# A change to a kernel

A Trainium2 kernel in raw Bass. Each change is traced through the code before it is run; then its result is given, and at the end why.

## The inputs

From the reference program:

~~~python
D_MODEL = 1024
BATCH = 1
SEQ = 512
DEPTH = 2
N_MIXERS = 2
NORM_EPS = 1e-6
GDN_K_HEADS = 8
GDN_V_HEADS = 16
GDN_HEAD_K = 128
GDN_HEAD_V = 128
GDN_CONV = 4
GDN_CHUNK = 64
GDN_QK = GDN_K_HEADS * GDN_HEAD_K
GDN_V = GDN_V_HEADS * GDN_HEAD_V
GDN_CONV_DIM = 2 * GDN_QK + GDN_V
GDN_PROJ = GDN_CONV_DIM + GDN_V + 2 * GDN_V_HEADS
SC_WIDTH = 2 * D_MODEL
SC_CONV = 3
SC_PROJ = 4 * SC_WIDTH
N_GDN_LAYERS = (DEPTH + 1) // 2
N_SC_LAYERS = DEPTH // 2
DEPTH_2 = 1
NSA_WIDTH = D_MODEL // 2
POOL_WIDTH = D_MODEL // 4
SGU_WIDTH = D_MODEL // 4
MIX_WIDTH = NSA_WIDTH + POOL_WIDTH + SGU_WIDTH
NSA_HEADS = 8
NSA_KV_GROUPS = 2
HEADS_PER_GROUP = NSA_HEADS // NSA_KV_GROUPS
HEAD_DIM = NSA_WIDTH // NSA_HEADS
KV_WIDTH = NSA_KV_GROUPS * HEAD_DIM
GATE_WIDTH = NSA_HEADS * 3
CMP_STRIDE = 16
CMP_LEN = 2 * CMP_STRIDE
CMP_HIDDEN = 2 * HEAD_DIM
SEL_BLOCK = 64
SEL_TOPK = 16
N_LOCAL_SEL = 2
SEL_RATIO = SEL_BLOCK // CMP_STRIDE
SEL_AGG = (1.0, 2.0, 2.0, 2.0, 1.0)
WINDOW = 512
def setup_inputs(seed=0):
    out = dict(first_inputs(seed))
    for name, value in second_inputs(seed + 1).items():
        if name != "x":
            out[name + "_2"] = value
    return out
def setup_inputs(seed=0):
    import zlib
    import numpy as np
    out = dict(_drawn_inputs(seed))
    spreads = {}
    factors = {'rel_bias_2': 3.515,
     'cmp_pos_2': 3.424,
     'cmp_b1_2': 41.045,
     'cmp_b2_2': 24.021,
     'sgu_norm_g_2': 2.728,
     'sgu_norm_b_2': 44.515,
     'conv_b_2': 8.0}
    for name, (base, spread) in spreads.items():
        noise = np.random.default_rng([zlib.crc32(name.encode()), seed]).standard_normal(out[name].shape)
        drawn = base * np.exp(spread * noise) if base else spread * noise
        out[name] = __import__('jax').numpy.asarray(drawn.astype(out[name].dtype))
    for name, factor in factors.items():
        out[name] = (out[name] * factor).astype(out[name].dtype)
    return out
~~~

## The kernel

This version passes the check below. Parts that the changes do not touch are left out, as marked.

~~~python
import itertools
import numpy as np
import concourse.bass as bass
from concourse import mybir
from contextlib import ExitStack
S = 512
D = 1024
P = 128
KD = D // P
NT = S // P
EPS = 1e-6
NEG = -1.0e30
KH, VH = 8, 16
# ... lines 14 to 30 left out
SLOT = 2048
def shape_constants():
    i = np.arange(P)
    row, col = i[:, None], i[None, :]
    parts = [np.eye(P), row <= col, np.where(row <= col, 0.0, NEG)]
# ... lines 36 to 56 left out
        self.eng, self.sem, self.base, self.n = eng, sem, 0, 0
    def did(self, ins):
        ins.then_inc(self.sem, 1)
        self.n += 1
        return self.now()
# ... lines 62 to 67 left out
        self.base, self.n = self.start + i * per, 0
    def leave(self, times):
        assert self.n == self.per, (self.sem, self.n)
        self.base, self.n = self.start + times * self.per, 0
def build(nc, x, pre_norm_w, post_norm_w, gdn_w_in, gdn_conv_w, gdn_A_log, gdn_dt_bias, gdn_norm_w, gdn_w_out,
# ... lines 73 to 80 left out
    with ctx:
# ... lines 82 to 87 left out
        xT = sb("xT", P, KD, S)[:, :].rearrange("p (k s) -> p k s", k=KD)
        ring = sb("ring", P, 2, SLOT)[:, :].rearrange("p (r w) -> p r w", r=2)
        w_hi, w_lo = [sbr(n, 2 * SLOT).rearrange("p (r w) -> p r w", r=2) for n in ("w_hi", "w_lo")]
        h_hi, h_lo = [sbr(n, KD * S).rearrange("p (k s) -> p k s", k=KD) for n in ("h_hi", "h_lo")]
# ... lines 92 to 98 left out
        rs = sb("rs", P, S)
        sq = sb("sq", P, 2, S)[:, :].rearrange("p (r s) -> p r s", r=2)
# ... lines 101 to 104 left out
        ones = masks[:, 10, :]
        ARENA = 24160
        arena = sb("arena", P, ARENA)
        psum = [ctx.enter_context(nc.psum_tensor(f"bank{n}", [P, S], F32)) for n in range(8)]
# ... lines 109 to 123 left out
        PRE = [lambda k: cols[:, 4, k:k + 1], lambda k: cols[:, 4, 8 + k:9 + k],
               lambda k: cols[:, 4, 32 + k:33 + k], lambda k: cols[:, 4, 48 + k:49 + k], lambda k: cols[:, 4, 72 + k:73 + k]]
        POST = [lambda k: cols[:, 4, 16 + k:17 + k], lambda k: cols[:, 4, 24 + k:25 + k],
# ... lines 127 to 136 left out
        h_hi_ready = sem("h_hi_ready")
        ws_ready, ws_hi_ready = sem("ws_ready"), sem("ws_hi_ready")
        chunk_done = sem("chunk_done")
        act_out, dve_out = sem("act_out"), sem("dve_out")
        square_ready = sem("square_ready")
        square_used = sem("square_used")
        rms_ready = sem("rms_ready")
        h_ready = sem("h_ready")
        x_ready = sem("x_ready")
# ... lines 146 to 197 left out
        def conv_of(g, n):
            dst = (q_of[g % 2] + k_of[g % 2])[n] if n < 4 else v_of[g % 2][:, n - 4, :]
# ... lines 200 to 211 left out
        y_T, _ = cut(VH * S, KD, S)
# ... lines 213 to 426 left out
        last_rows, _ = cut(NT * D, NT, D)
        row_sums, row_factors = small[:, 20:24], small[:, 24:28]
        x_bank = lambda n: psum[(0, 2)[n % 2]][:, :]
        y_bank = lambda n: psum[(1, 3, 6)[n % 3]][:, :]
# ... lines 431 to 436 stand in the diff
            (0, 0, gdn_conv_w[0].rearrange("t (c p) -> (t c) p", p=P), 128),
            (1, 0, sc_conv_w[0].rearrange("t (c p) -> (t c) p", p=P), 48),
            (1, 48, pool_scale_2[0].rearrange("(c p) -> c p", p=P), 2),
# ... lines 440 to 458 left out
        def _(sp):
            st = {"n": 0}
            def slot_free(n):
                if n < 2:
                    return
                last = plan[n - 2]
                if last["kind"] == "split":
                    sp.wait_ge(split_ready, last["splits"])
                elif last["kind"] == "raw":
                    sp.wait_ge(chunk_done, last["read"])
                else:
                    sp.wait_ge(hid_done, 1 + (last["kind"] == "cmp1"))
# ... lines 471 to 480 left out
            wide = lambda n: (lambda r: r[:, 0:n * KD].rearrange("p (k c) -> p k c", k=KD))
# ... lines 482 to 614 left out
        def _(pe):
# ... lines 616 to 624 left out
            def take_bank(at):
# ... lines 626 to 628 left out
                if st["chunk"] >= 4:
                    pe.wait_ge(*taken(st["chunk"] - 4))
# ... lines 631 to 635 left out
            def chunk(weights, kt, rhs, n_rhs, first=True, last=True):
# ... lines 637 to 639 left out
                if last:
                    mm.then_inc(chunk_done, 1)
                return mm
            def product3(o, a_hi, a_lo, b_hi, b_lo, release=False, tiles=range(KD), tile_wait=None):
                for k in tiles:
                    if tile_wait is not None:
                        tile_wait(k)
                    pe.matmul(o, a_hi(k), b_hi(k), start=(k == tiles[0]), stop=False)
                    pe.matmul(o, a_hi(k), b_lo(k), start=False, stop=False)
                    mm = pe.matmul(o, a_lo(k), b_hi(k), start=False, stop=(k == tiles[-1]))
                    if release and k < KD - 1:
                        mm.then_inc(tile_used, 1)
                return mm
            def chunk3(slot, c, at=None, release=False, tiles=range(KD), tile_wait=None):
                b = take_bank(at)
                product3(psum[b][:, :], lambda k: w_hi[:, slot, k * 256 + c:k * 256 + c + P],
                         lambda k: w_lo[:, slot, k * 256 + c:k * 256 + c + P],
                         lambda k: h_hi[:, k, :], lambda k: h_lo[:, k, :], release, tiles, tile_wait).then_inc(chunk_done, 1)
            def rows3(t, w, n, c=0):
                b = take_bank(None)
                tok_t = slice(t * P, (t + 1) * P)
                product3(psum[b][:, 0:n], lambda k: h_hi[:, k, tok_t], lambda k: h_lo[:, k, tok_t],
                         lambda k: w[0](k)[:, c:c + n], lambda k: w[1](k)[:, c:c + n]).then_inc(chunk_done, 1)
            def norm_sum():
# ... lines 664 to 686 stand in the diff
                    if k:
                        half_tile(slab1, later, k - 1)
                    pe.wait_ge(h_ready, parts + k + 1)
                    low_products(slab, first, k)
                for n in range(KD - 1, 2 * KD):
                    half_tile(slab1, later, n)
                    if n == KD + 3:
                        norm_sum()
            def half_tile(slab, banks, n):
                k, side = n // 2, n % 2
                b, w = banks[side], slice(k * 256 + P * side, k * 256 + P * side + P)
                pe.matmul(psum[b][:, :], w_hi[:, slab, w], h_hi[:, k, :], start=(k == 0), stop=False)
                pe.matmul(psum[b][:, :], w_hi[:, slab, w], h_lo[:, k, :], start=False, stop=False)
# ... lines 700 to 710 stand in the diff
                    mm = pe.matmul(psum[b][:, :], w_hi[:, slab, w], h_lo[:, k, :], start=False, stop=(k == KD - 1))
                    if k == KD - 1:
                        mm.then_inc(chunk_done, 1)
            def out_tile(tiles, a, pair, k, sides=(0, 1)):
                kt, last = min(KD, tiles - KD * a), (tiles - 1) // KD
                if k == 0 and sides[0] == 0:
                    st["slab"] = next_slab()
                    if a == 0 and pair < 2:
                        for n in range(st["chunk"] - 4 - 2 * pair, st["chunk"] - 2 * pair):
# ... lines 720 to 724 left out
                for side in sides:
# ... lines 726 to 729 left out
                    if k == kt - 1:
                        mm.then_inc(chunk_done, 1)
                if pair == 3 and a < last and k < kt - 1:
                    mm.then_inc(tile_used, 1)
                if k == kt - 1:
                    st["chunk"] += len(sides)
            def wide_out(tiles, summed=True):
                passes = (tiles + KD - 1) // KD
                for a in range(passes):
                    for pair in range(4):
                        for sides in ((0,), (1,)) if (a, pair) == (passes - 1, 3) else ((0, 1),):
# ... lines 741 to 747 stand in the diff
            pe.wait_ge(ident_in, 32)
            pe.transpose(psum[0][:, S - P:S - P + 16], par_rows[0:16, 4, :], ident[0:16, 0:16]).then_inc(turned, 1)
            pe.wait_ge(turned_used, 1)
# ... lines 751 to 758 left out
            def first_pair():
                slab = plan[0]["pair"]
                st["n"] += 1
                banks = [take_bank(None) for _ in range(2)]
# ... lines 763 to 767 left out
                for k in range(KD):
                    pe.wait_ge(h_ready, k + 1)
# ... lines 770 to 775 left out
                for n in range(2):
                    for k in range(KD):
                        mm = pe.matmul(psum[banks[n]][:, :], part(w_lo, n, k), h_hi[:, k, :], start=False, stop=(k == KD - 1))
                    mm.then_inc(chunk_done, 1)
# ... lines 780 to 783 left out
            def token_logits():
                pe.wait_ge(ws_ready, 1)
                product3(psum[4][0:32, :], lambda k: ws_hi[:, k, :], lambda k: ws_lo[:, k, :],
                         lambda k: h_hi[:, k, :], lambda k: h_lo[:, k, :]).then_inc(ba_done, 1)
# ... lines 788 to 803 left out
            def project(n, tiles):
                for k in tiles:
# ... lines 806 to 813 left out
                    if k == KD - 1:
                        mm.then_inc(chunk_done, 1)
# ... lines 816 to 853 left out
            for g in range(GROUPS):
# ... lines 855 to 919 left out
                for lv in range(DEEP):
# ... lines 921 to 930 left out
                    def factor(h, ts):
# ... lines 932 to 1015 left out
            for pair in range(4):
# ... lines 1017 to 1021 left out
                for sides in ((0,), (1,)) if pair == 3 else ((0, 1),):
                    for k in range(KD):
# ... lines 1024 to 1035 stand in the diff
                    if n % 2 == 0:
                        pe.wait_ge(split_ready, plan[SC0]["splits"] + 4 * i + 4 + n // 2)
                    chunk3(n // 2 % 2, P * (n % 2), at=(sc_out_count + 8 * i + n + 5, n % 4), release=last and n == 7)
            for i in passes(pe, SC // 256 - 2):
                sc_chunks(i)
            sc_chunks(SC // 256 - 2, last=True)
            st["chunk"] += 56
            st["n"] += 28
            wide_out(SC // P)
            slab = lambda pos, c: (lambda k: ring[:, pos, k * 256 + c:k * 256 + c + P])
# ... lines 1046 to 1062 left out
            def pool_product(c):
                for f in range(2):
                    r = slice(64 * f, 64 * f + 64)
# ... lines 1066 to 1068 left out
            pe.wait_ge(*taken(plan[MIX0 - 1]["end"] - 1))
            for qi in range(NT):
                for h in range(ATT_H):
# ... lines 1072 to 1081 stand in the diff
            wide_rows()
            for h in range(4):
                mm = pe.transpose(psum[5][:, h * P:(h + 1) * P], spatial_rows[:, h, :], ident)
# ... lines 1085 to 1091 left out
            product3(psum[b][0:24, :], lambda k: ws_hi[:, k, 0:24], lambda k: ws_lo[:, k, 0:24],
                     lambda k: h_hi[:, k, :], lambda k: h_lo[:, k, :]).then_inc(chunk_done, 1)
# ... lines 1094 to 1128 left out
            def value_rows(t):
                if t >= 2:
                    pe.wait_ge(act_out, v_rows_out + t - 2)
                b = 6 + t % 2
                tok_t = slice(t * P, (t + 1) * P)
                product3(psum[b][:, 0:256], lambda k: h_hi[:, k, tok_t], lambda k: h_lo[:, k, tok_t],
                         wide3(v_slab)[0], wide3(v_slab)[1]).then_inc(chunk_done, 1)
# ... lines 1136 to 1176 left out
            def pair_values(s, u):
# ... lines 1178 to 1181 left out
                if pair == 0:
                    pe.wait_ge(act_out, v_rows_out + NT - 1)
# ... lines 1184 to 1226 left out
            def mix_proj(c):
                if c < 4:
# ... lines 1229 to 1231 left out
                    mix_part(c, range(0, 4)).then_inc(chunk_done, 1)
# ... lines 1233 to 1247 left out
            for n in range(4):
                pos = next_slab()
                for side in range(2):
# ... lines 1251 to 1257 stand in the diff
            chunk3(Q0["pair"], P)
            for n in range(3):
                pair3()
            def mem_values(t):
                if t == 0:
                    st["slab"] = next_slab()
                pos = st["slab"]
                chunk(lambda k: mem_T[:, k, t * P:(t + 1) * P], KD, lambda k: ring[:, pos, k * 256:k * 256 + 256], 256)
# ... lines 1266 to 1268 left out
            for n in range(len(mem_units) + 3):
# ... lines 1270 to 1288 left out
                if m >= 0 and m % 4 == 3:
# ... lines 1290 to 1292 left out
                    for c in range(2):
                        chunk(lambda t: mem_v[:, t, HD * h + P * c:HD * h + P * c + P], MT, lambda t: mem_probT[:, 2 * (h % 2) + t, :], S)
            mem_slab = next_slab()
            chunk3(mem_slab, 0, tile_wait=lambda k: pe.wait_ge(*taken(head_chunk[k])))
# ... lines 1297 to 1305 stand in the diff
                    pe.wait_ge(split_ready, plan[FF1 + 2 + v]["splits"] + 2 * jj)
                    for s in range(2):
                        chunk3(v, P * s, at=(up_out_count + 4 * jj + 2 * v + s + 1, (FF0 + 2 * v + s) % 4), release=last and v + s == 2)
            for jj in passes(pe, FK // 2 - 2):
                up_chunks(jj)
            up_chunks(FK // 2 - 2, last=True)
# ... lines 1312 to 1318 stand in the diff
                for j in range(4):
                    mm = pe.transpose(x_bank(n)[:, j * P:(j + 1) * P], xT[:, 4 * (n // NT) + j, n % NT * P:(n % NT + 1) * P], ident)
                mm.then_inc(x_back_done, 1)
# ... lines 1322 to 1332 left out
            pe.wait_ge(square_used, base + KD - 1)
            for t in range(NT):
                pe.matmul(psum[5][:, t:t + 1], rs[:, t * P:(t + 1) * P], ones[:, 0:1], start=True, stop=True)
            pe.wait_ge(square_ready, base + KD)
# ... lines 1337 to 1343 left out
        def _(act):
# ... lines 1345 to 1348 left out
            def split_hi(n, arrived=None, used=None, split=None):
# ... lines 1350 to 1354 left out
                if used is not None:
                    act.wait_ge(chunk_done, used)
                act.activation(w_hi[:, plan[n]["pair"], :], ring[:, n % 2, :], ACT.Copy).then_inc(w_hi_ready, 1)
            def split_hi_half(n):
                act.wait_ge(slot_in[n % 2], plan[n]["arrived"])
                act.wait_ge(chunk_done, plan[n - 2]["end"] - 1)
                act.activation(side_of(w_hi[:, plan[n]["pair"], :], 0), side_of(ring[:, n % 2, :], 0), ACT.Copy).then_inc(w_hi_ready, 1)
            def inverse_rms(bank, out_, scale, done, tmp=None):
                own.did(act.activation(out_, bank, ACT.Ln, bias=eps, scale=scale))
# ... lines 1364 to 1370 stand in the diff
            def post_norm(layer, early=None, y_T=y_T, beside=lambda k: None, ahead=lambda pair: None, wide=False):
                for k in range(KD):
                    n = st["chunk"]
                    bank = psum[k if wide else n % 4][:, :]
                    if k % 2 == 0:
                        ahead(k // 2)
                    if k == KD - 2 and early is not None:
                        split_hi(early)
# ... lines 1379 to 1390 stand in the diff
                act.activation(h_hi[:, k, :], source, ACT.Copy).then_inc(out_hi, 1)
            def next_tiles(first, a, tiles, source, ready):
                for k in range(min(KD, tiles - KD * a)):
# ... lines 1394 to 1396 left out
                    else:
                        act.wait_ge(chunk_done, plan[first + 4 * a - 1]["end"])
                    out_high(k, source[:, KD * a + k, :], ready, KD * a + k + 1)
            def first_tiles(first, tiles, source, ready):
                for k in tiles:
                    if k < KD - 1:
                        st["used"] += 1
                        act.wait_ge(tile_used, st["used"])
                    else:
# ... lines 1406 to 1414 stand in the diff
                act.wait_ge(sum_done, st["layer"])
                inverse_rms(psum[7][:, :], rs[:, :], 1.0 / D, rms_ready)
            for m, row, src, n in sorted(par[:9], key=lambda p: p[0] != 4):
# ... lines 1418 to 1420 left out
            for t in range(NT):
                if t < NT - 1:
                    act.wait_ge(x_in[t], 16)
                    act.activation(x_scaled_rows[:, t, :], x_rows[:, t, :], ACT.Square, accum_out=ssq[:, 0, t:t + 1]).then_inc(x_summed, 1)
# ... lines 1425 to 1427 left out
                act.activation(ssq[:, 1, t:t + 1], ssq[:, 1, t:t + 1], ACT.Exp, scale=-0.5).then_inc(x_rstd, 1)
            split_hi(0)
            act.wait_ge(turned_used, 1)
            for k in range(KD):
                act.wait_ge(x_turned, k + 1)
                act.activation(h_hi[:, k, :], psum[k][:, :], ACT.Copy, scale=PRE[0](k)).then_inc(h_hi_ready, 1)
# ... lines 1434 to 1467 left out
            def silu(g, n):
                dst = (q_of[g % 2] + k_of[g % 2])[n] if n < 4 else v_of[g % 2][:, n - 4, :]
                act.wait_ge(conv_done, 8 * g + n + 1)
                act.activation(dst, dst, ACT.Silu).then_inc(silu_done, 1)
            def projected(g, n):
                c = st["chunk"]
                act.wait_ge(chunk_done, c + 1)
                if n < 8:
                    dst, channel_tile = conv_of(g, n)
                    act.activation(dst, psum[c % 4][:, :], ACT.Copy, scale=GCONV(TAPS - 1, channel_tile)).then_inc(act_out, 1)
                else:
                    if g == 0 and n == 8:
                        act.wait_ge(table_stored, 32)
                    act.activation(z_of(g, n - 8), psum[c % 4][:, :], ACT.Silu).then_inc(act_out, 1)
# ... lines 1482 to 1484 left out
            def table_copy(n):
                act.wait_ge(table_done, n + 1)
                act.activation(table[0:ATT_H, n // 2, 512 * (n % 2):512 * (n % 2) + 512], psum[6 + n % 2][0:ATT_H, :], ACT.Copy,
                               scale=(1.0, -1.0)[n // 2]).then_inc(table_out, 1)
# ... lines 1489 to 1536 left out
            for g in range(GROUPS):
                ahead = g + 1 < GROUPS
                v_T = v_of[g % 2]
                for n in range(4):
                    act.wait_ge(kk_done, 4 * g + n + 1)
                    dst = (kk, kq)[n // 2][:, n % 2, :]
# ... lines 1543 to 1584 left out
                parts = (lambda v: v, lambda v: v.rearrange("p (t b c) -> p t b c", t=NT, b=2)[:, :, :, 0:32],
                         lambda v: v.rearrange("p (t c) -> p t c", t=NT)[:, :, 0:64])
                for lv in range(DEEP):
# ... lines 1588 to 1596 left out
                    for h in range(HG):
# ... lines 1598 to 1601 left out
                        act.activation(parts[lv](level_P(h))[lower_rows], parts[lv](psum[4 + h][:, :])[lower_rows], ACT.Copy,
                                       scale=-1.0).then_inc(p_ready, 1)
# ... lines 1604 to 1819 left out
            def mem_values_out(n):
                c = value_chunk[n]
                act.wait_ge(chunk_done, c + 1)
                act.activation(mem_v[:, n % 2, n // 2 * 256:n // 2 * 256 + 256], psum[c % 4][:, 0:256], ACT.Copy).then_inc(act_out, 1)
# ... lines 1824 to 1826 left out
            for n in range(len(mem_units) + 4):
# ... lines 1828 to 1836 left out
                if 0 <= m < len(mem_units):
                    h, qi = mem_units[m]
                    act.wait_ge(mpT_done, m + 1)
                    if h >= 2:
                        act.wait_ge(chunk_done, head_chunk[2 * h - 3] + 1)
                    act.activation(mem_probT[:, 2 * (h % 2):2 * (h % 2) + 2, qi * P:(qi + 1) * P],
                                   psum[6 + m % 2][:, 0:MEM].rearrange("p (t i) -> p t i", t=MT), ACT.Copy).then_inc(mpT_out, 1)
                if n in head_out_at:
                    for k in (2 * head_out_at[n], 2 * head_out_at[n] + 1):
                        act.wait_ge(chunk_done, head_chunk[k] + 1)
                        act.activation(h_hi[:, k, :], psum[head_chunk[k] % 4][:, :], ACT.Copy).then_inc(out_hi, 1)
# ... lines 1848 to 1880 left out
            for k in range(KD):
                if k in (0, 2):
                    split_hi(FOUT + 10 + k // 2)
                act.wait_ge(chunk_done, st["chunk"] + k + 1)
                square_tile(k, psum[k][:, :])
                if k < KD - 1:
                    act.activation(ff_y[:, k, :], psum[k][:, :], ACT.Copy, scale=POST[4](k)).then_inc(act_out, 1)
# ... lines 1888 to 1894 left out
            act.activation(row_factors, row_factors, ACT.Exp, scale=-0.5).then_inc(rms_ready, 1)
# ... lines 1896 to 1898 left out
        def _(dve):
# ... lines 1900 to 1907 left out
            def split_lo_halves(n):
                half = lambda v, side: side_of(v[:, plan[n]["pair"], :], side)
# ... lines 1910 to 1912 left out
                dve.wait_ge(chunk_done, plan[n - 2]["end"])
# ... lines 1914 to 1916 left out
                dve.tensor_tensor(half(w_lo, 1), raw(1), half(w_hi, 1).bitcast(F32), ALU.subtract).then_inc(split_ready, 1)
            def out_low(k, source, done=out_ready):
                st["hi"] += 1
                dve.wait_ge(out_hi, st["hi"])
                dve.tensor_tensor(h_lo[:, k, :], source, h_hi[:, k, :].bitcast(F32), ALU.subtract).then_inc(done, 1)
            def next_tiles(a, tiles, source):
# ... lines 1923 to 1930 stand in the diff
                    dve.wait_ge(square_ready, base + k + 1)
                    if k == 0:
                        dve.tensor_copy(rs[:, :], sq[:, 0, :]).then_inc(square_used, 1)
                    else:
                        dve.wait_ge(square_used, base + k)
                        dve.tensor_tensor(rs[:, :], rs[:, :], sq[:, k % 2, :], ALU.add).then_inc(square_used, 1)
                    beside(k)
            def post_norm(beside=lambda k: None, between=lambda k: None, ahead=lambda pair: None, second=None):
                layer = st["layer"]
# ... lines 1940 to 1959 stand in the diff
                    added(k)
                    between(k)
                low_part(KD - 1)
                dve.wait_ge(x_squared, 8 * layer + 8)
                for far in (1, 2, 4):
                    for k in range(0, KD, 2 * far):
                        ins = dve.tensor_tensor(y_T[:, k, :], y_T[:, k, :], y_T[:, k + far, :], ALU.add)
                        if far < 4:
                            own.did(ins)
                    if far < 4:
                        own.settle()
# ... lines 1971 to 1977 stand in the diff
                    own.did(dve.tensor_scalar(dst, src, w, None, ALU.mult))
                else:
                    own.did(dve.tensor_scalar(dst, src, w, bias, ALU.mult, ALU.add))
                for s in range(1, taps):
                    own.settle()
                    ins = dve.scalar_tensor_tensor(out=dst[:, s:S], in0=src[:, 0:S - s], scalar=weight(taps - 1 - s),
                                                   in1=dst[:, s:S], op0=ALU.mult, op1=ALU.add)
# ... lines 1985 to 2000 left out
            dve.tensor_tensor_reduce(x_scaled_rows[:, NT - 1, :], x_rows[:, NT - 1, :], x_rows[:, NT - 1, :], 1.0, 0.0,
                                     ALU.mult, ALU.add, ssq[:, 0, NT - 1:NT]).then_inc(x_summed, 1)
# ... lines 2003 to 2005 left out
            for k in range(KD):
                dve.wait_ge(h_hi_ready, k + 1)
                dve.scalar_tensor_tensor(out=h_lo[:, k, :], in0=psum[k][:, :], scalar=PRE[0](k), in1=h_hi[:, k, :].bitcast(F32),
                                         op0=ALU.mult, op1=ALU.subtract).then_inc(h_ready, 1)
# ... lines 2010 to 2040 left out
            def token_columns():
# ... lines 2042 to 2048 left out
                dve.tensor_tensor(tmpA, tmpB, ln_beta, ALU.add).then_inc(tok_act, 1)
# ... lines 2050 to 2054 left out
            def convolved(g, n):
                dst, channel_tile = conv_of(g, n)
                src = psum[n % 4]
                dve.wait_ge(act_out, 12 * g + n + 1)
# ... lines 2059 to 2127 left out
            for g in range(GROUPS):
# ... lines 2129 to 2182 left out
                if ahead:
                    dve.wait_ge(h_ready, 8)
                    convolved(g + 1, 0)
                for c in range(NCH):
# ... lines 2187 to 2206 left out
                    for h in range(HG):
# ... lines 2208 to 2213 left out
                        if c < NCH - 1:
                            dve.scalar_tensor_tensor(out=state[:, h, :], in0=state[:, h, :], scalar=e_end[:, col:col + 1],
                                                     in1=psum[4 + h][:, P:2 * P], op0=ALU.mult, op1=ALU.add).then_inc(state_ready, 1)
                        dve.wait_ge(resid_ready, r0 + h + 1)
                        dve.tensor_tensor(v_T[:, h, i], v_T[:, h, i], psum[4 + h][:, 2 * P:3 * P], ALU.add).then_inc(scan_done, 1)
# ... lines 2219 to 2229 left out
            split_lo(SC0 + 2)
            norm_ready()
            own.did(dve.tensor_tensor(rs_squared, rs[:, :], rs[:, :], ALU.mult))
# ... lines 2233 to 2241 stand in the diff
                of_bank(1, u[1], rs_squared)
                if not first:
                    split_lo(SC0 + 2, plan[SC0 + 2]["splits"] + 4 * i)
                of_bank(2, b[0], rs[:, :])
                of_bank(3, b[1], rs[:, :])
                split_lo(SC0 + 3, plan[SC0 + 3]["splits"] + 4 * i)
                for s in range(2):
# ... lines 2249 to 2254 left out
                    if s == 0 and not last:
                        split_lo(SC0 + 4, plan[SC0 + 4]["splits"] + 4 * i)
                if last:
                    split_lo(SOUT)
                for s in range(2):
                    if last and s == 1:
# ... lines 2261 to 2267 stand in the diff
                if not last:
                    split_lo(SC0 + 5, plan[SC0 + 5]["splits"] + 4 * i)
                for s in range(2):
# ... lines 2271 to 2273 left out
            sc_tiles(0, False, first=True)
# ... lines 2275 to 2290 left out
            def of_bank(c, dst, scale=1.0):
                dve.wait_ge(chunk_done, c + 1)
# ... lines 2293 to 2324 left out
            dve.tensor_reduce(var, sgu_t, AX.X, ALU.add).then_inc(var_ready, 1)
# ... lines 2326 to 2336 left out
            src, dst = pool_x, pool_b
            for shift, r0, c0 in ((1, 0, 0), (2, 64, 0), (4, 0, 1), (8, 64, 1)):
                parts = {(0, 0): [(0, P, 0, 2)], (64, 0): [(64, P, 0, 1), (0, P, 1, 2)], (0, 1): [(0, P, 1, 2)],
# ... lines 2340 to 2344 left out
                src, dst = dst, (pool_a if dst is pool_b else pool_b)
# ... lines 2346 to 2362 left out
            dve.tensor_tensor(sgu_v, sgu_v, sgu_gb[:, 1:2, :].to_broadcast([P, NT, 256]), ALU.add).then_inc(sgu_norm, 1)
# ... lines 2364 to 2514 left out
            def pair_tiles(jj, last, first=False):
                for v in range(2):
                    for s in range(2):
# ... lines 2518 to 2523 left out
                        dve.wait_ge(chunk_done, FF0 + 4 * jj + 2 * v + s + 1)
                        dve.tensor_tensor(ff_raw[:, 2 * v + s, :], psum[(FF0 + 2 * v + s) % 4][:, :], rs[:, :], ALU.mult).then_inc(dve_out, 1)
# ... lines 2526 to 2547 left out
            for q in range(5, 9):
                split_lo(FOUT + q)
# ... lines 2550 to 2562 stand in the diff
                dve.scalar_tensor_tensor(out=piece(out_rows_sb, n), in0=y_bank(n), scalar=row_factors[:, n % NT:n % NT + 1],
                                         in1=piece(last_rows, n), op0=ALU.mult, op1=ALU.add).then_inc(final_dve, 1)
        @block.gpsimd
        def _(pool):
            def split_lo(n):
                pool.wait_ge(w_hi_ready, plan[n]["splits"])
                pool.wait_ge(split_ready, plan[n]["splits"] - 1)
                pool.tensor_tensor(w_lo[:, plan[n]["pair"], :], ring[:, n % 2, :], w_hi[:, plan[n]["pair"], :].bitcast(F32), ALU.subtract)\
# ... lines 2571 to 2578 left out
            pool.wait_ge(h_hi_ready, KD)
# ... lines 2580 to 2590 left out
            pool.wait_ge(chunk_done, plan[SC0 - 1]["end"])
# ... lines 2592 to 2629 left out
~~~

## The check

Each version is built for the chip and then run in the instruction-level simulator with its race detector on. The run must end, and the outputs must be finite and agree with the reference within bounds. A version can fail by a data race, a semaphore race, a deadlock, NaN or inf, wrong values, a read of memory that it has not written, or a refusal by the build. The simulator fills memory that was never written with NaN and refuses most reads of bytes that still belong to an earlier tile.

## Change 1, to the kernel above

~~~diff
--- before.py
+++ after.py
@@ -431,6 +431,13 @@
         piece = lambda rows, n: rows[:, n % NT, 512 * (n // NT):512 * (n // NT) + 512]
         assert all(plan[FF1 + v]["pair"] == v for v in range(2))
         square_sum = y_T[:, 0, :]
+        HALVED = (0, 1, 3)
+        halves, every = [slice(0, S // 2), slice(S // 2, S)], slice(0, S)
+        halved_before = lambda layer: sum(n < layer for n in HALVED)
+        squares_before = lambda layer: 8 * layer + halved_before(layer)
+        roots_before = lambda layer: 2 * layer + halved_before(layer)
+        units_of = lambda layer: ([(0, half) for half in halves] if layer in HALVED else [(0, every)]) + [(k, every) for k in range(1, KD)]
+        units_before = lambda layer: 8 * layer + halved_before(layer)
         rs_squared = sq[:, 0, :]
         rs_col = lambda t: small[:, 13 + t:14 + t]
         par = [
@@ -664,23 +671,37 @@
                 pe.wait_ge(squares_summed, st["layer"])
                 pe.matmul(psum[7][:, :], ones, square_sum, start=True, stop=True).then_inc(sum_done, 1)
             def out_sum(b=7):
-                base = 8 * st["layer"]
+                base = squares_before(st["layer"])
                 pe.wait_ge(square_used, base + KD - 1)
                 pe.matmul(psum[b][:, :], ones, rs[:, :], start=True, stop=False)
                 pe.wait_ge(square_ready, base + KD)
                 pe.matmul(psum[b][:, :], ones, sq[:, (KD - 1) % 2, :], start=False, stop=True).then_inc(square_used, 1)
                 st["layer"] += 1
+            def half_sums(*totals):
+                base = squares_before(st["layer"])
+                pe.wait_ge(square_used, base + KD - 1)
+                for n, (total, half) in enumerate(zip(totals, halves)):
+                    pe.matmul(psum[total][:, 0:S // 2], ones, rs[:, half], start=True, stop=False)
+                    pe.wait_ge(square_ready, base + KD + n)
+                    pe.matmul(psum[total][:, 0:S // 2], ones, sq[:, (KD - 1) % 2, half], start=False, stop=True).then_inc(square_used, 1)
+                st["layer"] += 1
             def keep_clock(bank, n):
                 for _ in range(n):
                     pe.matmul(R2(psum[bank][:, :]), ident_r, negmask_r.unsqueeze(1).to_broadcast([P, NT, P]), start=True, stop=True)
-            def first_four(parts, idle):
+            def first_four(idle, parts=0):
                 pe.wait_ge(*taken(st["chunk"] - 4))
                 keep_clock(4, idle)
                 first = [take_bank(None) for _ in range(2)]
                 slab = next_slab()
+                parts += KD - 7 + units_before(st["layer"] - 1)
                 for k in range(KD):
-                    pe.wait_ge(h_hi_ready, parts + k + 1)
-                    high_products(slab, first, k)
+                    if k == 0:
+                        for n, half in enumerate(halves):
+                            pe.wait_ge(h_hi_ready, parts + n)
+                            high_products(slab, first, k, half)
+                    else:
+                        pe.wait_ge(h_hi_ready, parts + k + 1)
+                        high_products(slab, first, k)
                     if k == 1:
                         later = [take_bank(None) for _ in range(2)]
                         slab1 = next_slab()
@@ -700,11 +721,11 @@
                 mm = pe.matmul(psum[b][:, :], w_lo[:, slab, w], h_hi[:, k, :], start=False, stop=(k == KD - 1))
                 if k == KD - 1:
                     mm.then_inc(chunk_done, 1)
-            def high_products(slab, banks, k):
+            def high_products(slab, banks, k, i=every):
                 for side, b in enumerate(banks):
                     w = slice(k * 256 + P * side, k * 256 + P * side + P)
-                    pe.matmul(psum[b][:, :], w_hi[:, slab, w], h_hi[:, k, :], start=(k == 0), stop=False)
-                    pe.matmul(psum[b][:, :], w_lo[:, slab, w], h_hi[:, k, :], start=False, stop=False)
+                    pe.matmul(psum[b][:, i], w_hi[:, slab, w], h_hi[:, k, i], start=(k == 0 and i.start == 0), stop=False)
+                    pe.matmul(psum[b][:, i], w_lo[:, slab, w], h_hi[:, k, i], start=False, stop=False)
             def low_products(slab, banks, k):
                 for side, b in enumerate(banks):
                     w = slice(k * 256 + P * side, k * 256 + P * side + P)
@@ -741,7 +762,7 @@
                             for k in range(min(KD, tiles - KD * a)):
                                 out_tile(tiles, a, pair, k, sides)
                 if summed:
-                    out_sum(5)
+                    half_sums(5, 6)
             pe.wait_ge(eps_set, 3)
             for _ in range(4):
                 pe.matmul(psum[7][:, :], state[:, 0, :], state.rearrange("p h c -> p (h c)"), start=True, stop=True)
@@ -1024,12 +1045,18 @@
                         if pair >= 2 and k == KD // 2 and sides[0] == 0:
                             x_tiles_back((4 * pair - 6, 4 * pair - 5))
                         out_tile(VH, 1, pair, k, sides)
-            out_sum(5)
-            first_four(8, 14)
+            half_sums(5, 6)
+            first_four(6)
             for n in range(4, 8):
                 if n % 2 == 0:
                     sc_slab = next_slab()
-                chunk3(sc_slab, P * (n % 2))
+                if n == 7:
+                    chunk3(sc_slab, P)
+                    continue
+                product3(psum[n][:, :], lambda k: w_hi[:, sc_slab, k * 256 + P * (n % 2):k * 256 + P * (n % 2) + P],
+                         lambda k: w_lo[:, sc_slab, k * 256 + P * (n % 2):k * 256 + P * (n % 2) + P],
+                         lambda k: h_hi[:, k, :], lambda k: h_lo[:, k, :]).then_inc(chunk_done, 1)
+                st["chunk"] += 1
             sc_out_count = taken(plan[SC0 - 1]["end"])[1] - 1
             def sc_chunks(i, last=False):
                 for n in range(8):
@@ -1072,10 +1099,10 @@
                     c0, r = NC * (4 * qi + h % 4), slice(32 * (h // 4), 32 * (h // 4) + NC)
                     mm = pe.transpose(psum[6 + h // 4][:, c0:c0 + NC], prob_T[r, h % 4, qi * P:(qi + 1) * P], ident[r, r])
             mm.then_inc(turn_done, 2)
-            first_four(16, 8)
+            first_four(0)
             pe.wait_ge(turn_in, 48)
             pe.transpose(psum[4][:, 0:64], pos_rows[0:64, :], ident[0:64, 0:64]).then_inc(turn_done, 1)
-            pe.wait_ge(rms_ready, 2 * st["layer"])
+            pe.wait_ge(rms_ready, roots_before(st["layer"]))
             for t in range(NT):
                 mm = pe.transpose(psum[6][:, t * P:(t + 1) * P], rs[:, t * P:(t + 1) * P], ident)
             mm.then_inc(rs_turned, 1)
@@ -1251,7 +1278,7 @@
                     chunk(slab(pos, 128 * side), KD, lambda k: mem_T[:, k, :], MEM)
                     if n + side == 0:
                         out_sum()
-            pe.wait_ge(h_ready, 32)
+            pe.wait_ge(h_ready, KD + units_before(3))
             pe.wait_ge(split_ready, Q0["splits"])
             chunk3(Q0["pair"], 0)
             norm_sum()
@@ -1297,9 +1324,9 @@
             chunk3(mem_slab, P)
             for n in range(3):
                 pair3()
-            out_sum()
+            half_sums(7, 6)
             assert st["chunk"] == FF0 and st["n"] == FF1
-            first_four(32, 14)
+            first_four(6)
             up_out_count = taken(FF0)[1] - 1
             def up_chunks(jj, last=False):
                 for v in range(2):
@@ -1312,7 +1339,7 @@
             st["chunk"] += 2 * FK - 4
             st["n"] += FK - 2
             wide_out(FK, summed=False)
-            base = 8 * st["layer"]
+            base = squares_before(st["layer"])
             def x_rows_of(n):
                 if n >= 2:
                     pe.wait_ge(x_back, KD + n - 1)
@@ -1364,7 +1391,7 @@
                 own.settle()
                 act.activation(out_, out_, ACT.Exp, scale=-0.5).then_inc(done, 1)
             def square_tile(k, src):
-                n = 8 * st["layer"] + k
+                n = squares_before(st["layer"]) + k
                 if n >= 2:
                     act.wait_ge(square_used, n - 1)
                 act.activation(sq[:, k % 2, :], src, ACT.Square).then_inc(square_ready, 1)
@@ -1379,12 +1406,22 @@
                     if k == KD - 1 and early is not None:
                         split_hi_half(early + 1)
                     act.wait_ge(chunk_done, n + 1)
+                    if k == KD - 1 and layer in HALVED:
+                        act.wait_ge(square_used, squares_before(layer) + k - 1)
+                        for half in halves:
+                            act.activation(sq[:, k % 2, half], bank[:, half], ACT.Square).then_inc(square_ready, 1)
+                        st["last"] = bank
+                        st["layer"] += 1
+                        for half, total in zip(halves, (5, 6) if wide else (7, 6)):
+                            act.wait_ge(square_used, squares_before(layer) + k + 1 + (half.start > 0))
+                            inverse_rms(psum[total][:, 0:S // 2], rs[:, half], 1.0 / D, rms_ready)
+                        return
                     square_tile(k, bank)
                     act.activation(y_T[:, k, :], bank, ACT.Copy, scale=POST[layer](k)).then_inc(act_out, 1)
                     st["chunk"] += 1
                     beside(k)
                 st["layer"] += 1
-                act.wait_ge(square_used, 8 * st["layer"])
+                act.wait_ge(square_used, squares_before(st["layer"]))
                 inverse_rms(psum[5 if wide else 7][:, :], rs[:, :], 1.0 / D, rms_ready)
             def out_high(k, source, ready, n):
                 act.wait_ge(ready, n)
@@ -1406,9 +1443,14 @@
                         act.wait_ge(chunk_done, plan[first - 1]["end"])
                     out_high(k, source[:, k, :], ready, k + 1)
             def pre_norm(layer, between):
-                for k in range(KD):
-                    act.wait_ge(x_ready, 8 * layer - 8 + k + 1)
-                    act.activation(h_hi[:, k, :], xT[:, k, :], ACT.Copy, scale=PRE[layer](k)).then_inc(h_hi_ready, 1)
+                for u, (k, i) in enumerate(units_of(layer - 1)):
+                    act.wait_ge(x_ready, units_before(layer - 1) + u + 1)
+                    act.activation(h_hi[:, k, i], xT[:, k, i], ACT.Copy, scale=PRE[layer](k)).then_inc(h_hi_ready, 1)
+                    if i == halves[0]:
+                        continue
+                    if i == halves[1]:
+                        act.activation(y_T[:, KD - 1, :], st["last"], ACT.Copy, scale=POST[layer - 1](KD - 1)).then_inc(act_out, 1)
+                        st["chunk"] += 1
                     act.activation(y_T[:, k, :], xT[:, k, :], ACT.Square).then_inc(x_squared, 1)
                     between(k)
             def norm_rms():
@@ -1923,8 +1965,8 @@
                 for k in range(min(KD, tiles - KD * a)):
                     out_low(k, source[:, KD * a + k, :])
             def sum_squares(ahead, beside=lambda k: None):
-                base = 8 * st["layer"]
-                dve.wait_ge(h_ready, base + 8)
+                base = squares_before(st["layer"])
+                dve.wait_ge(h_ready, KD + 8 * st["layer"])
                 for k in range(KD - 1):
                     if k % 2 == 0:
                         ahead(k // 2)
@@ -1940,20 +1982,21 @@
                 sum_squares(ahead, beside)
                 if second is not None:
                     split_lo_halves(second)
-                dve.wait_ge(rms_ready, 2 * layer + 1)
                 if layer == 0:
                     dve.wait_ge(x_back, KD)
-                def scaled(k):
-                    own.did(dve.tensor_tensor(y_T[:, k, :], y_T[:, k, :], rs[:, :], ALU.mult))
-                def added(k):
+                def scaled(k, i=every):
+                    own.did(dve.tensor_tensor(y_T[:, k, i], y_T[:, k, i], rs[:, i], ALU.mult))
+                def added(k, i=every):
                     own.settle()
-                    dve.tensor_tensor(xT[:, k, :], xT[:, k, :], y_T[:, k, :], ALU.add).then_inc(x_ready, 1)
+                    dve.tensor_tensor(xT[:, k, i], xT[:, k, i], y_T[:, k, i], ALU.add).then_inc(x_ready, 1)
                 def low_part(k):
-                    dve.wait_ge(h_hi_ready, 8 * layer + 8 + k + 1)
+                    dve.wait_ge(h_hi_ready, KD + units_before(layer) + len(units_of(layer)) - KD + k + 1)
                     dve.scalar_tensor_tensor(out=h_lo[:, k, :], in0=xT[:, k, :], scalar=PRE[layer + 1](k), in1=h_hi[:, k, :].bitcast(F32),
                                              op0=ALU.mult, op1=ALU.subtract).then_inc(h_ready, 1)
-                scaled(0)
-                added(0)
+                for n, (k, i) in enumerate(units_of(layer)[:-(KD - 1)]):
+                    dve.wait_ge(rms_ready, roots_before(layer) + n + 1)
+                    scaled(k, i)
+                    added(k, i)
                 for k in range(1, KD):
                     scaled(k)
                     low_part(k - 1)
@@ -1971,7 +2014,7 @@
                 ins.then_inc(squares_summed, 1)
                 st["layer"] += 1
             def norm_ready():
-                dve.wait_ge(rms_ready, 2 * st["layer"])
+                dve.wait_ge(rms_ready, roots_before(st["layer"]))
             def conv(dst, src, taps, weight, bias=None):
                 w = weight(taps - 1)
                 if bias is None:
@@ -2233,9 +2276,10 @@
             own.settle()
             sc_base = plan[SC0 - 1]["end"]
             def sc_tiles(i, last, first=False):
+                bank_of = lambda n: psum[n if first and 4 <= n < 7 else n % 4][:, :]
                 def of_bank(n, dst, factor):
                     dve.wait_ge(chunk_done, sc_base + 8 * i + n + 1)
-                    ins = dve.tensor_tensor(dst, psum[n % 4][:, :], factor, ALU.mult)
+                    ins = dve.tensor_tensor(dst, bank_of(n), factor, ALU.mult)
                     ins.then_inc(dve_out, 1)
                 u, b, z = [[sc_in[:, 2 * m + s, :] for s in range(2)] for m in range(3)]
                 of_bank(0, u[0], rs_squared)
@@ -2261,7 +2305,7 @@
                         for k in range(3):
                             out_low(k, sc_out[:, k, :])
                     dve.wait_ge(chunk_done, sc_base + 8 * i + 7 + s)
-                    own.did(dve.tensor_tensor(z[s], psum[2 + s][:, :], rs[:, :], ALU.mult))
+                    own.did(dve.tensor_tensor(z[s], bank_of(6 + s), rs[:, :], ALU.mult))
                     own.settle()
                     dve.sem_inc(dve_out, 1)
                     dve.sem_inc(sc_scaled, 1)
@@ -2550,13 +2594,13 @@
             next_tiles(2, FK, ff_hid)
             split_lo(FOUT + 9)
             sum_squares(lambda pair: split_lo(FOUT + 10 + pair) if pair < 2 else None)
-            dve.wait_ge(square_ready, 8 * st["layer"] + KD)
+            dve.wait_ge(square_ready, squares_before(st["layer"]) + KD)
             dve.tensor_scalar(ff_y[:, KD - 1, :], psum[KD - 1][:, :], POST[4](KD - 1), None, ALU.mult).then_inc(final_dve, 1)
             dve.wait_ge(sum_done, 5)
             own.did(dve.tensor_copy(row_sums, psum[5][:, 0:NT]))
             own.settle()
             dve.tensor_tensor(row_sums, psum[4][:, 0:NT], row_sums, ALU.add).then_inc(squares_summed, 1)
-            dve.wait_ge(rms_ready, 2 * st["layer"] + 1)
+            dve.wait_ge(rms_ready, roots_before(st["layer"]) + 1)
             for n in range(2 * NT):
                 dve.wait_ge(x_back, KD + n + 1)
                 dve.wait_ge(final_done, n + 1)
~~~

### Trace

1. Hunks in order.
- Helpers: `HALVED = (0, 1, 3)`, `halves`, and the counters `squares_before`, `roots_before`, `units_before`, `units_of`.
- PE: `half_sums` writes two banks at `[:, 0:256]`. `first_four` splits k=0 into halves and waits on `h_hi_ready` with a computed `parts`. `high_products` takes a column slice.
- `wide_out` and the GDN end call `half_sums(5, 6)`; the memory block calls `half_sums(7, 6)`.
- SC chunks 4 to 6 of the first trip go to `psum[4..6]` without `take_bank`.
- PE waits on `rms_ready` and `h_ready` are recounted.
- ACT `post_norm`: two half squares and two `inverse_rms`, then an early return. The copy into `y_T[:, 7, :]` moves into `pre_norm`, with its `act_out`.
- DVE: new bases, tile 0 scaled and added per half, `bank_of` in `sc_tiles`, final waits recounted.

2. Counters. `halved_before` for layers 0 to 4 is 0, 1, 2, 2, 3. So `squares_before` = `units_before` = 0, 9, 18, 26, 35, and `roots_before` = 0, 3, 6, 8, 11.

3. `square_ready` and `square_used`, layer 0. ACT gives 1..7 for k=0..6 and 8, 9 for the halves. DVE brings `square_used` to 7. `half_sums` waits `square_used >= 7`, then `square_ready >= 8 + n`, and raises `square_used` to 8 and 9. ACT waits `0 + 7 + 1 + (half.start > 0)` = 8 and 9 before reading banks 5 and 6. The write to `sq[:, 1, half]` waits `square_used >= 6`, the DVE add of k=5. Layer 1 starts at 9 on both. Layer 2 is unhalved: base 18, `out_sum` ends at 26, and ACT waits `squares_before(3)` = 26. Layer 4 starts at 35 = 26 + 9. These counts agree.

4. `rs` in halves. `inverse_rms` writes `rs[:, halves[0]]` after `square_used >= 8`, when the PE has finished with that half. The PE's second pair reads `rs[:, halves[1]]`, which is disjoint. The second write waits for 9.

5. `first_four` on `h_hi_ready`. Layer 0: `parts = 0 + 8 - 7 + 0 = 1`. The waits are 1 and 2 for the halves, then `parts + k + 1` = 3..9. ACT's opening loop already raised the semaphore to 8 (`act.activation(h_hi[:, k, :], psum[k][:, :], ...).then_inc(h_hi_ready, 1)`). `pre_norm(1)` raises it to 9 for half 0, 10 for half 1, and 11..17 for k=1..7. The needed values are 9, 10, 11..17. DVE's `low_part` uses `KD + units_before + 9 - KD + k + 1` = 10 + k, which matches that numbering. The PE's waits sit 8 too low: `KD - 7` leaves out the opening eight.

6. What the low waits leave. In layer 0, waits 1..8 are already met, and k=7 waits 9, the increment of half 0 of tile 0. `high_products(slab, first, 0, halves[0])` reads `h_hi[:, 0, 0:256]`. Its only earlier orders are `taken(st["chunk"] - 4)`, `take_bank` and `next_slab`, considered below. ACT writes that slice in `pre_norm` after `x_ready >= 1`. That follows `rms_ready >= 1`, which follows `square_used >= 8` from the PE's own `half_sums`. So the PE runs from `half_sums` through `keep_clock(4, 6)` into the read, while the write is still behind ACT, DVE and ACT steps. Nothing printed makes the read wait for the write.

7. Do the other waits close it? `taken(st["chunk"] - 4)` names the fifth of the eight output chunks, copied out in `post_norm` at k=4, before `pre_norm`. `take_bank(None)` waits `taken(chunk - 4)` again, for k=4 and k=5. At k=1, `later` takes two more banks: `taken` of output chunks k=6 and k=7. The k=7 copy now sits in `pre_norm`, after the write of `h_hi[:, 0, halves[1]]`. That wait comes after both k=0 products and the k=1 products, so it cannot order them. The bodies of `taken` and `next_slab` are left out. The slab for `SC0` is split by `split_hi(early)` at k=6 of `post_norm`, also before `pre_norm`. The k=0 and k=1 reads of `h_hi` are therefore unordered against ACT's writes, and they would take the GDN output tiles still held there.

8. The `h_ready` wait in the same loop: `pe.wait_ge(h_ready, parts + k + 1)` = 2..9 in layer 0. `h_ready` has 8 from the opening and 8 per layer, so `h_lo[:, k, :]` needs 9 + k; the passing code passed 8 for this. `low_products` and `half_tile` read `h_lo` without order against `low_part`. For layer 1 `parts` = 10: `h_ready` waits 11..18 against a need of 17..24, and `h_hi_ready` waits 10.. against 18... For layer 3 `parts` = 27: 28..35 against 33..40. All low, so none hangs; the `first_four` of each layer races.

9. Could a semaphore ambiguity be met earlier? `h_hi_ready` is incremented only by ACT in the printed lines, and `h_ready` only by DVE. A low wait is met by a definite earlier increment. The fault shows as unordered memory access.

10. `pe.wait_ge(h_ready, KD + units_before(3))` = 8 + 26 = 34; the constant was 32. At that point `h_ready` has 8 + 8·3 = 32: the opening eight and `low_part` in layers 0, 1, 2. `low_part` still increments once per k, and `sum_squares` keeps `KD + 8 * layer`, which confirms 8 per layer. Values 33 and 34 come from layer 3's `low_part`, which needs `chunk3(Q0["pair"], 0)` and the further PE work behind this wait up to `half_sums(7, 6)`. This is a certain deadlock, but in layer 2, long after step 6.

11. Accumulation in halves. `start=(k == 0 and i.start == 0)` sets the flag once per bank. The Trainium skill, "PSUM — Partial Sum Buffer", states that this clears the written-bits of the whole bank, so the first matmul of half 1 overwrites and later ones add. The groups use disjoint columns, as that idiom requires.

12. The moved `y_T[:, 7, :]` copy. DVE's `scaled(7)` follows `low_part(5)`, which waits `h_hi_ready >= 15`, ACT's k=5 unit. The same page gives ScalarE's queue as strict FIFO and engine-attached increments as firing on completion; the copy is several instructions ahead of that unit. In layer 0 `st["last"]` is `psum[7]`, and the PE's `norm_sum` waits `squares_summed` before rewriting it. In layer 3 banks 7 and 6 hold the sums, and the last bank is `n % 4`.

13. SC banks 4..6. The direct `product3` calls follow `norm_sum`, hence `squares_summed`, after ACT's reads of banks 5 and 6. DVE's `bank_of` maps n=4..6 to the same banks on the first trip and n=7 to bank 3. `norm_ready` waits `roots_before(1)` = 3: two halves plus `norm_rms`.

14. Weighing. Two faults are found. The race on `h_hi[:, 0, 0:256]` in the first `first_four`, at the end of layer 0, lacks an ordering edge on every schedule, and the `h_lo` reads follow it. The deadlock at `h_ready >= 34` is certain but lies two layers later, so the run should stop on the race first. The deadlock is the second candidate, should the race go unreported. The forecast is a data race.

Verdict before the run: it fails with a data race (chance of passing: 2 in 100).

### Result

The version failed with a data race.

~~~text
RaceCondition: Single-core race (core 0)
WRITE(h_hi) without proper synchronization with prior op READ(h_hi) which is PE instruction #3455, but this WRITE is only synchronized with PE instructions through #3445.
Prior Instruction I-4556 :  PE Matmult out=[dt.float32@bank1_set:[[512, 128], [1, 256]]] in=[dt.float32r@h_hi_set:[[4096, 128], [1, 256]], dt.float32r@w_lo_set+128:[[4096, 128], [1, 128]]] start_tensor_calc=False stop_tensor_calc=False tile_size=(128, 128) tile_position=(0, 0) 
Current Instruction I-10205 : ACT Activation wait:S[x_ready]>=1 out=[dt.float32r@h_hi_set:[[4096, 128], [1, 256]]] in=[dt.float32@xT_set:[[4096, 128], [1, 256]], 0, dt.float32@cols_set+520:[[640, 128], [1, 1]], 0] func=ActivationFunctionType.Copy  update:S[h_hi_ready]++1
~~~

## Trying a fix

Steps 5 and 6 found it: the PE read is the `w_lo`, side 1, half 0 product for `h_hi[:, 0, 0:256]`, and the ACT write at `x_ready >= 1` is `pre_norm`'s. Steps 8 and 10 found the `h_ready` slips; the patch mends all three.

~~~diff
--- before.py
+++ after.py
@@ -694,5 +694,5 @@
                 first = [take_bank(None) for _ in range(2)]
                 slab = next_slab()
-                parts += KD - 7 + units_before(st["layer"] - 1)
+                parts += KD + 1 + units_before(st["layer"] - 1)
                 for k in range(KD):
                     if k == 0:
@@ -708,5 +708,5 @@
                     if k:
                         half_tile(slab1, later, k - 1)
-                    pe.wait_ge(h_ready, parts + k + 1)
+                    pe.wait_ge(h_ready, KD * st["layer"] + k + 1)
                     low_products(slab, first, k)
                 for n in range(KD - 1, 2 * KD):
@@ -1279,5 +1279,5 @@
                     if n + side == 0:
                         out_sum()
-            pe.wait_ge(h_ready, KD + units_before(3))
+            pe.wait_ge(h_ready, 4 * KD)
             pe.wait_ge(split_ready, Q0["splits"])
             chunk3(Q0["pair"], 0)
~~~

The `h_hi_ready` waits become 9 to 17, 18 to 26 and 35 to 43 for layers 0, 1 and 3, each the increment of its own unit. The `h_ready` waits start at 9, 17 and 33, and the memory block waits for 32; all are reached. The risk is a further fault that the first one hid: a left-out wait on `x_ready`, or a bank or `y_T` ordering around the moved copy. Chance of passing: 83 in 100.

The patched version passed the check.

The run confirms the three edits together (the patched version was not run on a chip); it tests none alone. The patch cures the fault: each `h_hi_ready` wait names its own unit, `KD * st["layer"] + k + 1` names its own tile, and 32 is reached. It adds no order beyond need and keeps the halves, the moved copy and the extra banks. The default `parts=0` is left over but harmless.

## Why change 1 failed

The rule comes from the code: a wait on a cumulative semaphore must count all earlier increments, the opening eight included. Before the change, `first_four(8, 14)` began both waits at 9. A wait above the last reachable increment never ends, so `h_ready`, still raised once per tile, needs its own base. A chip would be harmed too (not run): the Trainium skill, "Trainium Architecture — The Big Picture", states that engines synchronize only through semaphores.

The trace in hindsight. Steps 5 and 6 hold and decided it. Step 7 rested partly on the left-out bodies of `taken` and `next_slab`; the message settles that neither orders this read. Its remark on GDN output tiles held in `h_hi` remains a likely inference. Step 8 is too broad in one detail: the `half_tile` calls for `n` from 12 to 15 come after `norm_sum`, whose wait on `squares_summed` puts their reads of `h_lo` tiles 6 and 7 behind every `low_part`; the earlier calls lack that order. The `h_lo` races of step 8 and the deadlock of step 10 were not seen in a run; the patched version uses the counts computed there and passed. Steps 11 to 13 concern lines that it keeps.

To carry over. When a change splits a unit so that two semaphores that shared one base (`h_hi_ready` and `h_ready`) advance at different rates, recount every wait on each from the first increment in the kernel and compare it with the other engine's wait on the same semaphore.
